# A change to a kernel

A Trainium2 kernel in raw Bass. Each change is traced through the code before it is run; then its result is given, and at the end why.

## The inputs

From the reference program:

~~~python
D_MODEL = 1024
BATCH = 1
SEQ = 256
DEPTH = 2
N_MIXERS = 2
Q_BLOCK = 128
ROPE_THETA = 10000.0
NORM_EPS = 1e-6
DIFF_HEAD_DIM = 64
DIFF_HEADS = D_MODEL // (2 * DIFF_HEAD_DIM)
DIFF_QK_WIDTH = DIFF_HEADS * 2 * DIFF_HEAD_DIM
DIFF_V_DIM = 2 * DIFF_HEAD_DIM
DIFF_V_WIDTH = DIFF_HEADS * DIFF_V_DIM
MLA_NOPE = 128
MLA_ROPE = 64
MLA_QK_DIM = MLA_NOPE + MLA_ROPE
MLA_V = 128
MLA_HEADS = D_MODEL // MLA_V
MLA_Q_LORA = 3 * D_MODEL // 8
MLA_KV_LORA = D_MODEL // 4
MLA_A_WIDTH = MLA_Q_LORA + MLA_KV_LORA + MLA_ROPE
N_GROUPS = 8
EXPERTS_PER_GROUP = 8
N_EXPERTS = N_GROUPS * EXPERTS_PER_GROUP
TOP_K = 2
EXPERT_FF = D_MODEL // 4
DEPTH_2 = 1
HEAD_DIM = 64
N_HEADS_SWA = D_MODEL // (2 * HEAD_DIM)
N_KV_SWA = max(1, N_HEADS_SWA // 4)
N_HEADS_FOX = D_MODEL // (2 * HEAD_DIM)
WINDOW = 128
BLOCK = 128
D_FF = ((8 * D_MODEL // 3 + 127) // 128) * 128
CONV_WIDTH = 3
EPS = 1e-6
NEG = -1e30
Q_A = N_HEADS_SWA * HEAD_DIM
KV_A = N_KV_SWA * HEAD_DIM
F_B = N_HEADS_FOX
def setup_inputs(seed=0):
    out = dict(first_inputs(seed))
    for name, value in second_inputs(seed + 1).items():
        if name != "x":
            out[name + "_2"] = value
    return out
def setup_inputs(seed=0):
    import zlib
    import numpy as np
    out = dict(_drawn_inputs(seed))
    spreads = {}
    factors = {'diff_lambda_k2': 4.106,
     'mla_q_a_norm': 5.603,
     'mla_kv_a_norm': 2.992,
     'mla_q_norm': 7.694,
     'mla_k_norm': 5.313,
     'moe_b_group': 3.882,
     'moe_b_expert': 3.93,
     'b_ada_2': 3.371,
     'g_attn_2': 7.717,
     'b_f_2': 3.42,
     'sinks_2': 170.309,
     'g_mlp_2': 4.803,
     'conv_b_2': 8.0}
    for name, (base, spread) in spreads.items():
        noise = np.random.default_rng([zlib.crc32(name.encode()), seed]).standard_normal(out[name].shape)
        drawn = base * np.exp(spread * noise) if base else spread * noise
        out[name] = __import__('jax').numpy.asarray(drawn.astype(out[name].dtype))
    for name, factor in factors.items():
        out[name] = (out[name] * factor).astype(out[name].dtype)
    return out
~~~

## The kernel

This version passes the check below. Parts that the changes do not touch are left out, as marked.

~~~python
import math
from contextlib import ExitStack
import numpy as np
import concourse.bass as bass
from concourse import mybir
ALU = mybir.AluOpType
ACT = mybir.ActivationFunctionType
F32 = mybir.dt.float32
I32 = mybir.dt.int32
AX = mybir.AxisListType.X
P = 128
S = 256
TT = S // P
D = 1024
DC = D // P
EPS = 1e-6
NEG = -1e30
FAR = -NEG
NB = 512
RING = 12
UNIT = 2048
# ... lines 22 to 25 left out
PER = 4
# ... lines 27 to 37 left out
HEADS = 8
ROT = 64
MLA_Q, MLA_KV, MLA_QK, NOPE = 384, 256, 192, 128
DFF = 2816
LAMBDA_INIT = 0.8 - 0.6 * math.exp(0.0)
WINDOW = 128
# ... lines 44 to 46 left out
    def __init__(self, experts, cap):
        self.experts, self.cap, self.step = experts, cap, experts * (cap + 1)
PAIR, QUAD = Kind(2, CAP), Kind(4, NARROW)
# ... lines 50 to 53 left out
    rows = [j // k.cap * (k.cap + 1) + j % k.cap for k in (PAIR, QUAD)]
# ... lines 55 to 74 left out
    diagonal, earlier = np.where(k <= q, q - k, FAR), np.where(q + P - k < WINDOW, q + P - k, FAR)
    dist = np.concatenate([diagonal, earlier, diagonal], 1)
    before = (np.arange(P)[:, None] < np.arange(P)[None, :]).astype(np.float32)
# ... lines 78 to 82 left out
def build(nc, t, out):
    with ExitStack() as ctx:
        def sb(name, shape, dt=F32):
            return ctx.enter_context(nc.sbuf_tensor(name, shape, dt))
        class Signal:
            def __init__(self, handle, base=0):
                self.sem, self.base = handle, base
# ... lines 90 to 94 left out
        def shared(kind, total):
            if kind not in counted_up:
                counted_up[kind] = [ctx.enter_context(nc.semaphore(kind)), 0]
            signal = Signal(*counted_up[kind])
            counted_up[kind][1] += total
            return signal
        X = sb("X", [P, TT, D])
# ... lines 102 to 104 left out
        A = sb("A", [P, 8192])
# ... lines 106 to 114 left out
        ident, ones, before = at["ident"], at["ones"], at["before"]
# ... lines 116 to 121 left out
        gains2 = sb("gains2", [P, 2, DC])
# ... lines 123 to 128 left out
        cond_c = small[:, 44:52]
# ... lines 130 to 138 left out
        modc = sb("modc", [P, 4, DC])
        eb = pT[:, 0:2 * FF].rearrange("p (b n) -> p b n", b=2)
        modrow = sb("modrow", [P, NB])
# ... lines 142 to 144 left out
        bank = [ctx.enter_context(nc.psum_tensor(f"bank{i}", [P, NB], F32)) for i in range(8)]
        mod_dram = nc.dram_tensor("mod_scratch", (6 * D,), F32, kind="Internal").ap()
        loaded = sem("loaded")
        unit_full = [sem(f"unit_full{i}") for i in range(RING + EXTRA)]
        unit_done = sem("unit_done")
        dve_step, pool_step = sem("dve_step"), sem("pool_step")
        class Steps:
            def __init__(self, signal):
                self.count_sem, self.n, self.eng = signal, 0, None
            def done(self, ins):
                self.n += 1
                ins.then_inc(self.count_sem.sem, 1)
                self.eng.wait_ge(*self.count_sem(self.n))
# ... lines 158 to 171 stand in the diff
            first = [RING + 2, RING + 3, RING, RING + 1] + from_ring[0:11] + [RING + 4, RING + 5, RING + 6, from_ring[11]]
# ... lines 173 to 177 left out
        def slot(u):
            s = units[u][2]
            if s < RING:
                return ring[:, s, :]
            s -= RING
            return BC[:, s * UNIT:(s + 1) * UNIT] if s < IN_BC else A[:, (s - IN_BC) * UNIT:(s - IN_BC + 1) * UNIT]
# ... lines 184 to 190 stand in the diff
        class Stage:
            tensor = vector = scalar = gpsimd = sync = staticmethod(lambda eng: None)
        def norm_stage(tile_ready, gain, shift=None, extra=(), late_root=False):
# ... lines 194 to 293 left out
        def keep_warm(pe, b, width, times=1):
            for _ in range(times):
                nc.tensor.matmul(bank[b][:, 0:width], ident, konst[:, P:P + width], start=True, stop=True)
        class OutStage:
            def __init__(self, blocks, add_to, heads_norm=None, gain=None):
                self.blocks, self.add_to, self.heads_norm, self.gain = blocks, add_to, heads_norm, gain
                self.summed, self.added = shared("block_summed", 2), shared("block_added", 2 * TT)
                self.turned = shared("turn_done", 4)
                self.out_v, self.out_a = shared("turn_out_v", TT), shared("turn_out_a", TT)
# ... lines 303 to 337 left out
            def product(self, pe, n):
                for u, view, cn, _ in self.blocks[n][1]:
# ... lines 340 to 345 left out
                    i.then_inc(unit_done.sem, 1)
            def add(self, dve, tt, n):
# ... lines 348 to 354 stand in the diff
            def tensor(self, pe, i, heads_ready):
                if self.heads_norm:
                    if i == HEADS - 1:
                        self.turn_heads(pe, 0, 0, heads_ready)
                    if i == HEADS + 2:
                        self.turn_heads(pe, 0, 1, heads_ready)
                    counts = (2, 2, 0, 2, 2, 2, 1, 1)
                else:
                    if i == HEADS:
                        self.turn_heads(pe, 0, 0, heads_ready)
                        self.turn_heads(pe, 0, 1, heads_ready)
                    counts = (0, 2, 2, 2, 2, 2, 2, 2)
                if i >= HEADS:
                    self.pieces(pe, sum(counts[:i - HEADS]), sum(counts[:i - HEADS + 1]))
                if i == 2 * HEADS - 1:
                    self.turn_heads(pe, 1, 0, heads_ready)
                    self.left = sum(counts)
# ... lines 372 to 374 left out
            def scalar(self, act, i):
                if i == (HEADS - 1 if self.heads_norm else HEADS):
                    self.evac_heads(act, 0, 0)
                if i == 2 * HEADS - 1:
                    self.evac_heads(act, 1, 0)
            def vector(self, dve, i):
                if self.heads_norm:
                    if i in (HEADS - 2, 2 * HEADS - 2):
                        self.heads_norm(dve, i // HEADS, 0)
                    if i == HEADS + 1:
                        self.heads_norm(dve, 0, 1)
                if i == (HEADS + 2 if self.heads_norm else HEADS):
                    self.evac_heads(dve, 0, 1)
                if i == 2 * HEADS - 1:
                    self.add(dve, 0, 0)
# ... lines 390 to 393 left out
        def project_stage(name, ready, lhs, blocks, evac, fold=None, sbanks=(0, 1, 2, 3), turn_next=None, parted=None,
# ... lines 395 to 399 left out
            def last_unit(n):
                return blocks[n][1][-1][0]
            def tensor(pe):
                for n, (w, parts) in enumerate(blocks):
                    if n >= 2:
                        pe.wait_ge(*copied(2 * (n - 1)))
                    total = sum(p[2] for p in parts)
                    for tiles in ([(0,), (1,)] if n == 0 else [(0, 1)]):
                        if n == 0 and not column:
                            ready(pe, tiles[0])
                        seen = 0
                        for u, view, cn, keep in parts:
                            split = parted if parted and n == 0 and tiles[0] == 0 and seen == 0 else None
                            if split:
                                pe.wait_ge(*split(16))
                            else:
                                unit_here(pe, u)
                            for tt in tiles:
                                for c in range(cn):
                                    if split and c == cn // 2:
                                        unit_here(pe, u)
                                    if n == 0 and column:
                                        column(pe, tt, seen + c)
                                    if turn_next and n == 0 and tt == 0 and seen + c == total - 2:
                                        turn_next(pe)
                                    i = nc.tensor.matmul(ps(n, tt)[:, 0:w], lhs(seen + c, tt), view(slot(u))[:, c, :],
                                                         start=(seen + c == 0), stop=(seen + c == total - 1))
                            seen += cn
                            if tiles[-1] == 1:
                                i.then_inc((unit_done if not keep else kept[0]).sem, 1)
            kept = [sem(name + "_kept")] if any(p[3] for b in blocks for p in b[1]) else [None]
# ... lines 431 to 436 left out
            def block_ready(eng, n):
# ... lines 438 to 444 stand in the diff
                    for tt in range(TT):
                        evac(eng, n, tt, ps(n, tt)[:, 0:w]).then_inc(copied.sem, 1)
                    if fold:
                        fold(eng, n)
            st.tensor, st.drain, st.copied = tensor, drain, copied
            return st
        def square_units(w, ncols, order="(p c)", kc=DC, per=4, col0=0, nb=NB):
            src = w.rearrange("(p c) n -> p c n", c=kc) if order == "(p c)" else w.rearrange("(c p) n -> p c n", p=P)
            blocks = []
            for n0 in range(0, ncols, nb):
                wd = min(nb, ncols - n0)
                parts = []
                for c0 in range(0, kc, per):
                    cn = min(per, kc - c0)
                    def view(a, wd=wd, cn=cn):
                        return a[:, 0:cn * wd].rearrange("p (c n) -> p c n", c=cn)
                    u = plan(view, src[:, c0:c0 + cn, col0 + n0:col0 + n0 + wd])
# ... lines 462 to 468 stand in the diff
            turned, out_v, out_a = (shared("turn_done", len(fills)), shared("turn_out_v", by_scalar.count(False)),
# ... lines 470 to 472 left out
# ... lines 473 to 478 stand in the diff
                        fill_ready(pe, f)
                    for k, (src, w, dst, scale) in enumerate(fill):
                        for tt in range(TT):
                            i = nc.tensor.transpose(bank[bank0 + f % 2][0:w, k * S + tt * P:k * S + (tt + 1) * P],
                                                    src(tt), ident)
                    i.then_inc(turned.sem, 1)
# ... lines 485 to 500 left out
            def vector(dve):
                evac(dve, False)
            def scalar(act):
                evac(act, True)
            def done(eng):
                eng.wait_ge(*out_v(by_scalar.count(False)))
                eng.wait_ge(*out_a(by_scalar.count(True)))
# ... lines 508 to 510 left out
        def attention_stage(name, ready, heads, scale, bias, out, filler=None, mix=False, sink=0, squares=None,
# ... lines 512 to 530 left out
            def tensor(pe):
# ... lines 532 to 554 left out
                def sum_v(i):
                    tt, h, w = place(i)
                    pe.wait_ge(*copied(i + 1))
                    if i >= 1:
                        pe.wait_ge(*stored(i))
# ... lines 560 to 566 left out
# ... lines 567 to 581 stand in the diff
                        beside.tensor(pe, i + 1)
# ... lines 583 to 585 left out
            def heads_out(eng, tt, g):
                if heads_ready:
                    heads_ready(eng, tt, g)
                else:
                    eng.wait_ge(*stored(HEADS * tt + 4 * g + 4))
# ... lines 591 to 648 left out
            def scalar(act):
# ... lines 650 to 661 left out
                def copy(i):
# ... lines 663 to 666 left out
                    nc.scalar.activation(turned_p[:, i % 3, 0:outs * w], turn_bank[:, 0:outs * w],
                                         ACT.Copy).then_inc(copied.sem, 1)
                exps(0)
                exps(1)
                for i in range(items):
# ... lines 672 to 679 stand in the diff
                        act.wait_ge(*stored(i))
                        squares(act, i - 1)
                    out.scalar(act, i)
                if squares:
                    act.wait_ge(*stored(items))
                    squares(act, items - 1)
            def done(eng):
                eng.wait_ge(*stored(items))
# ... lines 688 to 729 left out
        first = sem("first")
# ... lines 731 to 802 left out
        def rope_vector(dve):
            for n in range(4):
                for tt in range(TT):
# ... lines 806 to 811 left out
                    t1 = rot1[:, 0, :].rearrange("p (g d) -> p g d", d=ROT)
                    t2 = rot1[:, 1, :].rearrange("p (g d) -> p g d", d=ROT)
                    rotate(dve, x, None, ROT, 8, n // 2, tt, t1, t2)
# ... lines 815 to 821 stand in the diff
# ... lines 822 to 825 left out
        jobs = []
# ... lines 827 to 829 left out
        def t1_ready(pe):
# ... lines 831 to 874 stand in the diff
# ... lines 875 to 878 left out
        def a1_ready(pe):
            t1.ready(pe)
            pe.wait_ge(*set_up(1))
            pe.wait_ge(*p1.copied(12))
# ... lines 883 to 907 left out
        o1 = OutStage(square_units(t["diff_w_out"][0], D, order="(c p)"), add_x, sub_norm, subln)
# ... lines 909 to 915 stand in the diff
# ... lines 916 to 935 left out
# ... lines 936 to 941 stand in the diff
# ... lines 942 to 985 left out
            def first_of(dst, values, top):
# ... lines 987 to 989 left out
# ... lines 990 to 998 stand in the diff
                block(2, 24, PAIR, PAIR)
                block(3, 30, PAIR, QUAD)
# ... lines 1001 to 1006 stand in the diff
# ... lines 1007 to 1011 left out
# ... lines 1012 to 1024 stand in the diff
# ... lines 1025 to 1027 left out
                for tt in range(TT):
# ... lines 1029 to 1035 stand in the diff
                        for tt in range(TT):
# ... lines 1037 to 1073 left out
                def block(b, m, kind, following, i=None):
# ... lines 1075 to 1081 left out
                    for part in range(2):
                        for q in range(n):
                            here(u0 + part * n + q)
                        next(g).then_inc(unit_done.sem, n)
                    if i is not None or b > 0:
                        share_out(b - 1)
                        last = add_rows(i is None and b == 1)
# ... lines 1089 to 1095 stand in the diff
                                         stop=True).then_inc(replicated.sem, 1)
# ... lines 1097 to 1107 left out
                    next(g).then_inc(unit_done.sem, n)
# ... lines 1109 to 1113 left out
                for k in range(2):
# ... lines 1115 to 1121 stand in the diff
                        block(i * PER + (4 + j), 36 + 12 * j, QUAD, QUAD, i)
# ... lines 1123 to 1358 left out
            def scalar(act):
# ... lines 1360 to 1373 left out
                def copy_hidden(rows):
                    return nc.scalar.activation(hidT[:, :, 0:rows],
                                                HID[:, 0:2 * P].rearrange("p (c n) -> p c n", c=2)[:, :, 0:rows], ACT.Copy)
# ... lines 1377 to 1384 stand in the diff
                        tokens(b + 1)
                    act.wait_ge(*after_down(m, kind))
                    nc.scalar.activation(yrow[:, NB:D], SIDE[1][:, :], ACT.Copy).then_inc(rows_a.sem, 1)
# ... lines 1388 to 1400 left out
            def sync(sp):
# ... lines 1402 to 1409 stand in the diff
                    n = kind.experts
# ... lines 1411 to 1417 left out
                def load_fixed(m):
                    expert, part = m // 12 * PER + m % PER, m % 12 // PER
                    load(m, (gate_w, up_w, down_w)[part], expert)
# ... lines 1421 to 1432 stand in the diff
                sp.wait_ge(*ordered(1))
# ... lines 1434 to 1445 left out
                pool.dma_start(tables, later["experts"]).then_inc(table_in.sem, 16)
# ... lines 1447 to 1460 left out
                eng.wait_ge(*added(2 * (tt + 1)))
# ... lines 1462 to 1468 stand in the diff
        def a1_left(eng):
            a1.ready(eng)
# ... lines 1471 to 1477 stand in the diff
# ... lines 1478 to 1504 left out
        q_l = A[:, 0:3072].rearrange("p (t h d) -> p t h d", t=TT, h=HEADS)
# ... lines 1506 to 1511 left out
        def copy_kv(eng, n, tt, ps):
# ... lines 1513 to 1516 left out
            return nc.scalar.activation(v_l[:, tt, 2 * n:2 * n + 2, :], kv[:, :, NOPE:], ACT.Copy, scale=r)
# ... lines 1518 to 1523 stand in the diff
# ... lines 1524 to 1527 left out
        def q_left(pe, tt):
            pe.wait_ge(*pq.copied(8))
# ... lines 1530 to 1545 left out
        pkv = project_stage("pkv", q_left, lambda c, tt: cT[:, 3 + c, tt * P:(tt + 1) * P], kv_blocks, copy_kv,
                            lambda act, n: heads_scalar(act, (8 + 2 * n, 9 + 2 * n)))
# ... lines 1548 to 1554 left out
        def heads_vector(dve):
# ... lines 1556 to 1561 stand in the diff
# ... lines 1562 to 1580 left out
        def l_turn(name, x, k, **how):
            jobs = []
            for h in range(HEADS):
# ... lines 1584 to 1590 stand in the diff
            pool.wait_ge(*n2.rooted(TT))
            nc.gpsimd.memset(BC[ROT:P, 16 * S:32 * S], 0.0).then_inc(pe_zeroed.sem, 1)
        def l_turned(pe):
# ... lines 1594 to 1633 stand in the diff
# ... lines 1634 to 1636 left out
        def z_unit(col):
            return plan(wide_unit, in_src[:, :, col:col + 2 * P])
        z_blocks = square_units(t["w_in_2"], 264, col0=VB + 2 * P)
        z_blocks.append((2 * P, [(z_unit(VB), wide_unit, DC, False)]))
        kv_unit = z_unit(KA)
# ... lines 1642 to 1645 left out
        pz = project_stage("pz", n3.tile, hT_lhs, z_blocks, copy_z, turn_next=lambda pe: n3.turn(pe, 1),
# ... lines 1647 to 1653 stand in the diff
# ... lines 1654 to 1674 left out
        class ForgetKeys:
            def tensor(self, pe, i):
                if i < 4:
# ... lines 1678 to 1683 stand in the diff
            def scalar(self, act, i):
                if i == 0:
                    channels_evac(act, 5)
            def vector(self, dve, i):
                if i == 2:
                    channels_evac(dve, 6)
            def keys_ready(self, pe, h):
                if h == SWA_PAIRS:
                    z_left(pe, 5)
                if h == SWA_PAIRS + 2:
# ... lines 1694 to 1700 stand in the diff
# ... lines 1701 to 1724 left out
        def forget_vector(dve):
            dve.wait_ge(*pz.copied(2))
            dv.done(nc.vector.tensor_tensor(f_raw, z[:, :, FB:FB + HEADS],
                                            f_bias.unsqueeze(1).broadcast_to([P, TT, HEADS]), ALU.add))
# ... lines 1729 to 1743 stand in the diff
# ... lines 1744 to 1820 left out
            pool.dma_start(gate_bias[k], t["b_ada_2"][m * D:(m + 1) * D].partition_broadcast(P)).then_inc(gate_in[k].sem, 16)
# ... lines 1822 to 1831 left out
# ... lines 1832 to 1838 stand in the diff
        down_src = t["w_down_2"].rearrange("(c p) n -> p c n", p=P)
        up_units = [[plan(lambda a: a.rearrange("p (c n) -> p c n", c=DC), up_src[:, :, c0 + j * 256:c0 + (j + 1) * 256])
# ... lines 1841 to 1908 left out
        def mlp_scalar(act):
# ... lines 1910 to 1916 stand in the diff
# ... lines 1917 to 1990 left out
        def _(pool):
# ... lines 1992 to 2003 left out
# ... lines 2004 to 2009 stand in the diff
        @block.scalar
        def _(act):
# ... lines 2012 to 2024 left out
# ... lines 2025 to 2030 stand in the diff
# ... lines 2031 to 2033 left out
# ... lines 2034 to 2039 stand in the diff
            last_scalar(act)
        @block.vector
        def _(dve):
            dv.eng = dve
            nc.vector.memset(pT[:, 0:NB], 0.0).then_inc(cleared.sem, 1)
# ... lines 2045 to 2050 left out
            close_vector_late(dve, o1, m1.norm)
# ... lines 2052 to 2057 stand in the diff
            a2.vector(dve)
            close_vector_late(dve, o2, m2.norm)
            m2.vector(dve)
            close_vector_ahead(dve, m2, n3)
# ... lines 2062 to 2067 stand in the diff
        def _(pe):
# ... lines 2069 to 2089 left out
            m2.tensor(pe)
# ... lines 2091 to 2096 stand in the diff
INPUTS = ["x", "attn_norm", "ffn_norm", "diff_w_in", "diff_q_norm", "diff_k_norm", "diff_lambda_q1",
# ... lines 2098 to 2118 left out
~~~

## The check

Each version is built for the chip and then run in the instruction-level simulator with its race detector on. The run must end, and the outputs must be finite and agree with the reference within bounds. A version can fail by a data race, a semaphore race, a deadlock, NaN or inf, wrong values, a read of memory that it has not written, or a refusal by the build. The simulator fills memory that was never written with NaN and refuses most reads of bytes that still belong to an earlier tile.

## Change 1, to the kernel above

~~~diff
--- before.py
+++ after.py
@@ -158,14 +158,18 @@
         dv, po = Steps(dve_step), Steps(pool_step)
         units = []
         cursor, filled, held = [0], [0] * (RING + EXTRA), [None] * (RING + EXTRA)
-        def take(s, view=None, src=None):
+        multiplied = []
+        def take(s, view=None, src=None, spread=None):
             filled[s] += 1
             units.append((view, src, s, filled[s], held[s]))
-            held[s] = len(units) - 1
-            return held[s]
-        def plan(view, src):
+            multiplied.append((multiplied[-1] if multiplied else 0) + (spread is None))
+            held[s] = unit_done(multiplied[-1]) if spread is None else spread
+            return len(units) - 1
+        def plan(view, src, spread=None):
             cursor[0] += 1
-            return take((cursor[0] - 1) % RING, view, src)
+            return take((cursor[0] - 1) % RING, view, src, spread)
+        def done_with(u):
+            return unit_done(multiplied[u])
         def plan_experts():
             base = len(units)
             from_ring = [(cursor[0] + k) % RING for k in range(RING)]
@@ -184,7 +188,7 @@
         def load_unit(sp, u):
             view, src, s, nth, earlier = units[u]
             if earlier is not None:
-                sp.wait_ge(*unit_done(earlier + 1))
+                sp.wait_ge(*earlier)
             sp.dma_start(view(slot(u)), src).then_inc(unit_full[s].sem, 16)
         def unit_here(pe, u):
             pe.wait_ge(*unit_full[units[u][2]](16 * units[u][3]))
@@ -348,7 +352,7 @@
                 if tt == 0:
                     dve.wait_ge(*self.summed(n + 1))
                 else:
-                    dve.wait_ge(*unit_done(self.blocks[n][1][-1][0] + 1))
+                    dve.wait_ge(*done_with(self.blocks[n][1][-1][0]))
                 self.add_to(tt, n, bank[2 * (1 - tt) + n][:, :]).then_inc(self.added.sem, 1)
             def ready(self, eng, tt):
                 eng.wait_ge(*self.added(2 * (tt + 1)))
@@ -438,7 +442,7 @@
                 if n in kept_of:
                     eng.wait_ge(*kept[0](kept_of[n]))
                 else:
-                    eng.wait_ge(*unit_done(last_unit(n) + 1))
+                    eng.wait_ge(*done_with(last_unit(n)))
             def drain(eng):
                 for n, (w, parts) in enumerate(blocks):
                     block_ready(eng, n)
@@ -462,7 +466,7 @@
                     parts.append((u, view, cn, False))
                 blocks.append((wd, parts))
             return blocks
-        def turn_stage(name, ready, jobs, scalar_only=False, fill_ready=None, bank0=4):
+        def turn_stage(name, ready, jobs, scalar_only=False, fill_ready=None, bank0=4, between=None):
             st = Stage()
             fills = [jobs[i:i + 2] for i in range(0, len(jobs), 2)]
             by_scalar = [scalar_only or f % 2 == 1 for f in range(len(fills))]
@@ -473,6 +477,8 @@
             def tensor(pe):
                 ready(pe)
                 for f, fill in enumerate(fills):
+                    if between:
+                        between(pe, f)
                     if f >= 2:
                         left(pe, f - 2)
                     if fill_ready:
@@ -567,15 +573,13 @@
                 for i in range(ahead):
                     score(i)
                 if filler:
-                    filler.tensor(pe, 0)
+                    filler.tensor(pe, DC - 1, DC)
                 if beside:
                     beside.tensor(pe, 0)
                 for i in range(items):
                     turn(i)
                     if i + ahead < items:
                         score(i + ahead)
-                    if filler and i + 1 < HEADS:
-                        filler.tensor(pe, i + 1)
                     if filler and i == HEADS + 2:
                         filler.bank_read(pe)
                     if beside:
@@ -672,8 +676,8 @@
                     copy(i)
                     if i + 2 < items:
                         exps(i + 2)
-                    if filler and i < HEADS:
-                        filler.scalar(act, i)
+                    if filler and i == HEADS:
+                        filler.scalar(act)
                     if beside:
                         beside.scalar(act, i)
                     if squares and i >= 1:
@@ -815,7 +819,10 @@
                     dve.wait_ge(*p1_rs(j + 1))
                     r = stat[:, 80 + 8 * (j % 2):88 + 8 * (j % 2)].unsqueeze(2).broadcast_to([P, 8, ROT])
                     dv.done(nc.vector.tensor_tensor(x, t1, r, ALU.mult))
+                    if j == 5:
+                        cond1.vector(dve, 2)
             nc.vector.tensor_copy(stat[:, 8:9], stat[:, 64:65]).then_inc(p1_qk.sem, 1)
+            cond1.vector(dve, DC - 2)
         def rope_gpsimd(pool):
             for j in range(8):
                 pool.wait_ge(*p1_ss(j + 1))
@@ -831,44 +838,54 @@
             pe.wait_ge(*p1_qk(1))
         t1 = turn_stage("t1", t1_ready, jobs)
         class Conditioning:
-            def __init__(self, g0, g1, heads, at_bank):
-                self.bank = bank[at_bank]
+            def __init__(self, g, at_bank, spread=DC):
+                self.g, self.bank, self.units, self.spread = g, bank[at_bank], [], spread
+                self.copied, self.stored = shared("mod_copied", 1), shared("mod_stored", 16)
+                self.formed, self.n = shared("mod_formed", spread), 0
+            def plan(self, n):
                 w = t["w_ada_2"].rearrange("(p c) n -> p c n", c=DC)
-                total = g1 - g0
-                self.jobs = [[] for _ in range(heads)]
-                self.copied = shared("mod_copied", total)
-                self.stored = shared("mod_stored", 16 * total)
-                self.total, self.g0 = total, g0
-                for k in range(total * DC):
-                    g, c = g0 + k // DC, k % DC
-                    u = plan(lambda a: a, w[:, c, g * UNIT:(g + 1) * UNIT])
-                    self.jobs[k * heads // (total * DC)].append((g, c, u))
-            def tensor(self, pe, h):
-                for g, c, u in self.jobs[h]:
-                    if c == 0 and g > self.g0:
-                        pe.wait_ge(*self.copied(g - self.g0))
-                    unit_here(pe, u)
+                for c in range(len(self.units), len(self.units) + n):
+                    self.units.append(plan(lambda a: a, w[:, c, self.g * UNIT:(self.g + 1) * UNIT],
+                                           self.formed(c + 2) if c < self.spread - 1 else None))
+            def vector(self, dve, n):
+                for c in range(self.n, self.n + n):
+                    u = self.units[c]
+                    unit_here(dve, u)
+                    if c == 0:
+                        i = nc.vector.tensor_scalar(slot(u), slot(u), cond_c[:, 0:1], None, ALU.mult)
+                    else:
+                        dve.wait_ge(*self.formed(c))
+                        i = nc.vector.scalar_tensor_tensor(out=slot(u), in0=slot(u), scalar=cond_c[:, c:c + 1],
+                                                           in1=slot(self.units[c - 1]), op0=ALU.mult, op1=ALU.add)
+                    i.then_inc(self.formed.sem, 1)
+                self.n += n
+            def tensor(self, pe, first, last):
+                for c in range(first, last):
+                    u = self.units[c]
+                    if c == self.spread - 1:
+                        pe.wait_ge(*self.formed(self.spread))
+                        rows = ones[:, 0:32]
+                    else:
+                        unit_here(pe, u)
+                        rows = cond_c[:, c:c + 1].broadcast_to([P, 32])
                     for q in range(4):
-                        i = nc.tensor.matmul(self.bank[32 * q:32 * q + 32, :], cond_c[:, c:c + 1].broadcast_to([P, 32]),
-                                             slot(u)[:, q * NB:(q + 1) * NB], start=(c == 0), stop=(c == DC - 1))
+                        i = nc.tensor.matmul(self.bank[32 * q:32 * q + 32, :], rows, slot(u)[:, q * NB:(q + 1) * NB],
+                                             start=(c == self.spread - 1), stop=(c == DC - 1))
                     i.then_inc(unit_done.sem, 1)
-            def scalar(self, act, h):
-                for g, c, u in self.jobs[h]:
-                    if c < DC - 1:
-                        continue
-                    j = g - self.g0
-                    act.wait_ge(*unit_done(u + 1))
-                    if g > 0:
-                        act.wait_ge(*self.stored(16 * j))
-                    nc.scalar.activation(modrow[:, :], self.bank[:, :], ACT.Copy).then_inc(self.copied.sem, 1)
-                    act.wait_ge(*self.copied(j + 1))
-                    act.dma_start(mod_dram[g * UNIT:(g + 1) * UNIT].rearrange("(q n) -> q n", q=4),
-                                  modrow[0:P:32, :]).then_inc(self.stored.sem, 16)
+            def scalar(self, act):
+                act.wait_ge(*done_with(self.units[-1]))
+                if self.g > 0:
+                    act.wait_ge(*self.stored(0))
+                nc.scalar.activation(modrow[:, :], self.bank[:, :], ACT.Copy).then_inc(self.copied.sem, 1)
+                act.wait_ge(*self.copied(1))
+                act.dma_start(mod_dram[self.g * UNIT:(self.g + 1) * UNIT].rearrange("(q n) -> q n", q=4),
+                              modrow[0:P:32, :]).then_inc(self.stored.sem, 16)
             def bank_read(self, eng):
-                eng.wait_ge(*self.copied(self.total))
+                eng.wait_ge(*self.copied(1))
             def ready(self, eng):
-                eng.wait_ge(*self.stored(16 * self.total))
-        cond1 = Conditioning(0, 1, HEADS, 3)
+                eng.wait_ge(*self.stored(16))
+        cond1, cond2, cond3 = Conditioning(0, 3), Conditioning(1, 3, 6), Conditioning(2, 3)
+        cond1.plan(DC)
         def diff_head(h):
             def part(m):
                 a, b = m * ROT, (m + 1) * ROT
@@ -909,7 +926,7 @@
         a1 = attention_stage("a1", a1_ready, [diff_head(h) for h in range(HEADS)], ROT ** -0.5, causal_bias, o1,
                              filler=cond1, mix=True, squares=sub_squares,
                              heads_ready=lambda eng, tt, g: eng.wait_ge(*n_out(2 * tt + g + 1)))
-        def moe(layer, name, x_ready, x_free, rows_free, slots_free, filler, after_norm=None,
+        def moe(layer, name, x_ready, x_free, rows_free, slots_free, early, after_norm=None,
                 last_vector=None):
             st = Stage()
             nrm = norm_stage(x_ready, gains[:, 1, layer, :], late_root=True)
@@ -936,6 +953,7 @@
             f_v, f_diagonal, f_replicated = sem(name + "_f_v"), sem(name + "_f_diagonal"), sem(name + "_f_replicated")
             gate_w, up_w, down_w = (t["moe_w_gate"][layer], t["moe_w_up"][layer], t["moe_w_down"][layer])
             base = plan_experts()
+            base_done = multiplied[base] - 1
             hot = A[:, 4096:4352].rearrange("p (t n) -> p t n", t=TT)
             share = A[:, 4352:4608]
             share_2 = A[:, 4608:4864]
@@ -990,9 +1008,9 @@
                 dv.done(nc.vector.scalar_tensor_tensor(out=dst, in0=seen, scalar=1.0, in1=equal,
                                                        op0=ALU.is_equal, op1=ALU.mult))
             def after_gates(m, kind):
-                return unit_done(m + (base + 2 * kind.experts))
+                return unit_done(m + (base_done + 2 * kind.experts))
             def after_down(m, kind):
-                return unit_done(m + (base + 3 * kind.experts))
+                return unit_done(m + (base_done + 3 * kind.experts))
             def first_blocks(block):
                 block(0, 0, QUAD, QUAD)
                 block(1, 12, QUAD, PAIR)
@@ -1001,6 +1019,8 @@
             def first_col(b):
                 return (0, QUAD.step, PAIR_COL, PAIR_COL + PAIR.step)[b] if b < 4 else QUAD_COL + (b - 4) * QUAD.step
             def tensor(pe):
+                def stand_in(times):
+                    keep_warm(pe, 1, NB, times)
                 pe.wait_ge(*table_in(48))
                 def logit(tt, c):
                     return nc.tensor.matmul(LOGITS[:, tt * 72:(tt + 1) * 72], hT_lhs(c, tt), router_w[:, c, :],
@@ -1012,13 +1032,11 @@
                 for c in range(DC // 2, DC):
                     nrm.column(pe, 0, c)
                     logit(0, c)
-                filler.tensor(pe, 0)
                 for c in range(DC):
                     nrm.column(pe, 1, c)
                     i = logit(1, c)
                 i.then_inc(logits.sem, 1)
-                for k in range(1, 6):
-                    filler.tensor(pe, k)
+                stand_in(4)
                 pe.wait_ge(*picked(1))
                 nc.tensor.matmul(COUNTS[:, 0:E], before, both[:, 0, :], start=True, stop=True)
                 nc.tensor.matmul(COUNTS[:, E:2 * E], ones, both[:, 0, :], start=True, stop=False)
@@ -1029,7 +1047,6 @@
                     i = nc.tensor.matmul(TOTALS[0:E, E:E + 8], both[:, tt, :], ones[:, 0:8], start=(tt == 0),
                                          stop=(tt == TT - 1))
                 i.then_inc(counted.sem, 1)
-                filler.tensor(pe, 6)
                 def gather(b):
                     pe.wait_ge(*one_hot(b + 1))
                     for c in range(DC):
@@ -1089,7 +1106,6 @@
                         if following is None:
                             last.then_inc(last_share.sem, 1)
                     if i is None and b == 0:
-                        filler.bank_read(pe)
                         pe.wait_ge(*diagonal(1))
                         nc.tensor.matmul(bank[0][:, :], ones, col_diag.rearrange("p k t s -> p (k t s)"), start=True, stop=True)
                         nc.tensor.matmul(bank[1][:, :], ones, weight_diag.rearrange("p k t s -> p (k t s)"), start=True,
@@ -1115,7 +1131,6 @@
                     i = nc.tensor.matmul(RANKS[:, (k + 1) * E:(k + 2) * E], ranks[:, 140 + k:141 + k].broadcast_to([E, P]),
                                          ident[0:E, 0:E], start=True, stop=True)
                 i.then_inc(rank_spread.sem, 1)
-                filler.tensor(pe, 7)
                 first_blocks(block)
                 with pe.Fori(0, LOOPED) as i:
                     for j in range(PER):
@@ -1377,8 +1392,6 @@
                 def block(b, m, kind, following, i=None):
                     act.wait_ge(*after_gates(m, kind))
                     nc.scalar.activation(eb[:, 0, :], GATE[:, 0:FF], ACT.Exp, scale=-1.0).then_inc(exped.sem, 1)
-                    if i is None and b == 0:
-                        filler.scalar(act, 7)
                     act.wait_ge(*h_turned(b + 1))
                     copy_hidden(P).then_inc(hT_ready.sem, 1)
                     if following is not None:
@@ -1402,8 +1415,10 @@
                 def load(m, w, expert, i=None):
                     u = base + m
                     s, earlier = units[u][2], units[u][4]
-                    if earlier is not None:
-                        sp.wait_ge(*unit_done(earlier + 1 if i is None else i * (12 * PER) + (earlier + 1)))
+                    if earlier is not None and i is None:
+                        sp.wait_ge(*earlier)
+                    elif earlier is not None:
+                        sp.wait_ge(earlier[0], i * (12 * PER) + earlier[1])
                     expert_src = w[bass.ds(expert, 1), :, :].rearrange("e (p c) n -> p (e c n)", p=P)
                     sp.dma_start(slot(u), expert_src).then_inc(unit_full[s].sem, 16)
                 def load_block(m, kind, numbers, parts=(0, 1, 2), i=None):
@@ -1421,12 +1436,19 @@
                 rows_free(sp)
                 load_fixed(16)
                 load_fixed(17)
-                for m, free in slots_free:
+                ring_first = list(range(4, 4 + early))
+                at_once = [slots_free[0:2], slots_free[2:]]
+                for m, free in at_once[0]:
+                    free(sp)
+                    load_fixed(m)
+                for m in ring_first:
+                    load_fixed(m)
+                for m, free in at_once[1]:
                     free(sp)
                     load_fixed(m)
                 x_free(sp)
                 load_fixed(15)
-                for m in range(4, 15):
+                for m in range(4 + early, 15):
                     load_fixed(m)
                 for m in range(18, 24):
                     load_fixed(m)
@@ -1462,7 +1484,6 @@
             st.tensor, st.vector, st.scalar, st.gpsimd, st.sync = tensor, vector, scalar, gpsimd, sync
             st.product, st.add, st.ready = product, add, tile_done
             return st
-        cond2 = Conditioning(1, 2, 8, 1)
         m1_base = len(units)
         def scored_by(stage, maps, item):
             return lambda eng: eng.wait_ge(*stage.scored(maps * (item + 1)))
@@ -1471,7 +1492,7 @@
             eng.wait_ge(*n_sq(TT * HEADS))
         first_half, second_half = scored_by(a1, 2, HEADS + 3), scored_by(a1, 2, 2 * HEADS - 1)
         m1 = moe(0, "m1", o1.ready, a1_left, t1.ready,
-                 [(0, t1.ready), (1, t1.ready), (2, first_half), (3, second_half)], cond2)
+                 [(0, t1.ready), (1, t1.ready), (2, first_half), (3, second_half)], 8)
         m1_units = (m1_base, m1_base + 3 * E)
         n2 = norm_stage(m1.ready, gains[:, 0, 1, :], late_root=True)
         A_WIDTH = MLA_Q + MLA_KV + ROT
@@ -1518,6 +1539,7 @@
         pq = project_stage("pq", lambda pe, tt: t3.ready(pe), lambda c, tt: cT[:, c, tt * P:(tt + 1) * P],
                            square_units(t["mla_w_qb"][0], 1536, kc=3, per=3, nb=2 * MLA_QK), copy_q,
                            lambda act, n: heads_scalar(act, (2 * n, 2 * n + 1)))
+        cond2.plan(4)
         kv_src = t["mla_w_kvb"][0].rearrange("(p c) n -> p c n", c=2)
         kv_blocks = []
         for n in range(2):
@@ -1556,6 +1578,7 @@
             for tt in range(TT):
                 nc.vector.tensor_copy(k_l[:, tt, :, NOPE:], hn[:, tt, MLA_Q + MLA_KV:A_WIDTH].unsqueeze(1)
                                       .broadcast_to([P, HEADS, ROT])).then_inc(l_pe.sem, 1)
+            cond2.vector(dve, 2)
             dve.wait_ge(*l_pe(2))
             n = L_HEADS
             t1_, t2_ = (a[:, 1536:1536 + n * ROT].rearrange("p (h d) -> p h d", h=n) for a in l_spare)
@@ -1584,7 +1607,14 @@
                 jobs.append((lambda tt, h=h: x[:, tt, h, 0:NOPE], P, nopeT[:, h, k, :], mla_gain[:, 5 + k:6 + k]))
                 jobs.append((lambda tt, h=h: x[:, tt, h, NOPE:], ROT, peT[0:ROT, h, k, :], None))
             return turn_stage(name, lambda pe: pe.wait_ge(*l_qk(8 * k + 8)), jobs, **how)
-        t4q = l_turn("t4q", q_l, 0, scalar_only=True)
+        def in_turns(pe, f):
+            if f == 0:
+                pe.wait_ge(*pkv.copied(8))
+            if f == 2:
+                cond2.tensor(pe, 5, 7)
+            if f == 3:
+                cond2.tensor(pe, 7, 8)
+        t4q = l_turn("t4q", q_l, 0, scalar_only=True, between=in_turns)
         t4k = l_turn("t4k", k_l, 1, bank0=6)
         def rotary_zero_gpsimd(pool):
             m1.ready(pool, 1)
@@ -1594,40 +1624,54 @@
             pe.wait_ge(*pe_zeroed(1))
             t4q.ready(pe)
             t4k.ready(pe)
+        def latents_ready(pe):
+            l_turned(pe)
+            cond2.bank_read(pe)
         def latent_head(h):
             pairs = [(lambda tt, x=x: x[:, h, 0, tt * P:(tt + 1) * P], lambda k0, k1, x=x: x[:, h, 1, k0:k1])
                      for x in (nopeT, peT)]
             return [pairs], lambda kt, m: v_l[:, kt, h, :]
+        cond2.plan(4)
         o2 = OutStage(square_units(t["mla_w_out"][0], D, order="(c p)"), add_x)
-        a2 = attention_stage("a2", l_turned, [latent_head(h) for h in range(HEADS)], MLA_QK ** -0.5, causal_bias, o2)
-        cond3 = Conditioning(2, 3, 8, 1)
+        a2 = attention_stage("a2", latents_ready, [latent_head(h) for h in range(HEADS)], MLA_QK ** -0.5, causal_bias, o2)
         m2_base = len(units)
         def rows_turned(eng):
             t4q.ready(eng)
             t4k.ready(eng)
         first_half_2, second_half_2 = scored_by(a2, 1, HEADS + 3), scored_by(a2, 1, 2 * HEADS - 1)
         m2 = moe(1, "m2", o2.ready, a2.ready, rows_turned,
-                 [(0, first_half_2), (2, first_half_2), (1, second_half_2), (3, second_half_2)], cond3, lambda pool: conditioning_gpsimd(pool),
+                 [(0, first_half_2), (2, first_half_2), (1, second_half_2), (3, second_half_2)], 8, lambda pool: conditioning_gpsimd(pool),
                  lambda dve: conditioning_vector(dve))
         m2_units = (m2_base, m2_base + 3 * E)
         mod_in, mod_ready = sem("mod_in"), sem("mod_ready")
         b_cols = stat[:, 256:288].rearrange("p (k c) -> p k c", k=4)
         MOD = (0, 1, 3, 4)
+        def load_columns(pool, k):
+            m = MOD[k]
+            pool.dma_start(modc[:, k, :], mod_dram[m * D:(m + 1) * D].rearrange("(p c) -> p c", c=DC)
+                           ).then_inc(mod_in.sem, 16)
+            pool.dma_start(b_cols[:, k, :], t["b_ada_2"][m * D:(m + 1) * D].rearrange("(p c) -> p c", c=DC)
+                           ).then_inc(mod_in.sem, 16)
         def conditioning_gpsimd(pool):
+            cond1.ready(pool)
+            cond2.ready(pool)
+            for k in range(3):
+                load_columns(pool, k)
+        def scale_column(k):
+            dv.done(nc.vector.tensor_scalar(modc[:, 2 * k + 1, :], modc[:, 2 * k + 1, :], 1.0, None, ALU.add))
+            return nc.vector.tensor_tensor(modc[:, 2 * k + 1, :], modc[:, 2 * k + 1, :], gains2[:, k, :], ALU.mult)
+        def conditioning_vector(dve):
+            dve.wait_ge(*mod_in(16 * 6))
+            dv.done(nc.vector.tensor_tensor(modc[:, 0:3, :], modc[:, 0:3, :], b_cols[:, 0:3, :], ALU.add))
+            scale_column(0).then_inc(mod_ready.sem, 1)
+            dve.wait_ge(*mod_ready(1))
+        def last_column_gpsimd(pool):
             cond3.ready(pool)
-            for k, m in enumerate(MOD):
-                pool.dma_start(modc[:, k, :], mod_dram[m * D:(m + 1) * D].rearrange("(p c) -> p c", c=DC)
-                               ).then_inc(mod_in.sem, 16)
-                pool.dma_start(b_cols[:, k, :], t["b_ada_2"][m * D:(m + 1) * D].rearrange("(p c) -> p c", c=DC)
-                               ).then_inc(mod_in.sem, 16)
-        def conditioning_vector(dve):
+            load_columns(pool, 3)
+        def last_column_vector(dve):
             dve.wait_ge(*mod_in(16 * 8))
-            dv.done(nc.vector.tensor_tensor(modc[:, :, :], modc[:, :, :], b_cols, ALU.add))
-            for k in range(2):
-                dv.done(nc.vector.tensor_scalar(modc[:, 2 * k + 1, :], modc[:, 2 * k + 1, :], 1.0, None, ALU.add))
-                i = nc.vector.tensor_tensor(modc[:, 2 * k + 1, :], modc[:, 2 * k + 1, :], gains2[:, k, :], ALU.mult)
-            i.then_inc(mod_ready.sem, 1)
-            dve.wait_ge(*mod_ready(1))
+            dv.done(nc.vector.tensor_tensor(modc[:, 3, :], modc[:, 3, :], b_cols[:, 3, :], ALU.add))
+            scale_column(1).then_inc(mod_ready.sem, 1)
         n3 = norm_stage(m2.ready, modc[:, 1, :], shift=modc[:, 0, :], extra=[(mod_ready, 1)])
         z = A[:, 0:TT * HYB_IN].rearrange("p (t n) -> p t n", t=TT)
         QA, KA, VA, QB, KB, VB, FB = 0, 512, 640, 768, 1280, 1792, 2304
@@ -1647,7 +1691,10 @@
                            column=n3.column)
         kT = BC[:, 0:6 * S].rearrange("p (j s) -> p j s", s=S)
         qT = BC[:, 6 * S:14 * S].rearrange("p (j s) -> p j s", s=S)
-        turned_units = [kv_unit] + [z_unit(col) for col in (QA, QA + 2 * P, QB, QB + 2 * P, KB, KB + 2 * P)]
+        turned_units = [kv_unit]
+        for col, n in zip((QA, QA + 2 * P, QB, QB + 2 * P, KB, KB + 2 * P), (3, 1, 2, 1, 1, 0)):
+            cond3.plan(n)
+            turned_units.append(z_unit(col))
         z_out_v, z_out_a = sem("z_out_v"), sem("z_out_a")
         def z_left(eng, f):
             eng.wait_ge(*(z_out_a if f % 2 else z_out_v)(f // 2 + 1))
@@ -1678,6 +1725,8 @@
                     f = 5 + i // 2
                     if i % 2 == 0:
                         z_left(pe, f - 4 if f == 5 else 4)
+                    if i == 0:
+                        cond3.bank_read(pe)
                     channel_block(pe, f, i % 2)
                 elif i < HEADS:
                     keep_warm(pe, 3, 2 * P)
@@ -1694,7 +1743,7 @@
                     z_left(pe, 6)
         forget_keys = ForgetKeys()
         def channels_evac(eng, f):
-            eng.wait_ge(*unit_done(turned_units[f] + 1))
+            eng.wait_ge(*done_with(turned_units[f]))
             ps = channel_bank(f)
             copy = (lambda dst, src: nc.scalar.activation(dst, src, ACT.Copy)) if f % 2 else nc.vector.tensor_copy
             pairs = ps[:, :].rearrange("p (j s) -> p j s", j=2)
@@ -1729,15 +1778,18 @@
             nc.vector.tensor_scalar(f_low, f_raw, 0.0, None, ALU.min)
             dv.done(nc.vector.tensor_scalar(f_abs, f_raw, -1.0, None, ALU.mult))
             nc.vector.tensor_tensor(f_abs, f_abs, f_raw, ALU.max).then_inc(fx.sem, 1)
+            cond3.vector(dve, 3)
             dve.wait_ge(*fx_exp(1))
             nc.vector.tensor_scalar(f_abs, f_abs, 1.0, None, ALU.add).then_inc(fx.sem, 1)
             dve.wait_ge(*fx_log(1))
             nc.vector.tensor_tensor(f_log, f_low, f_abs, ALU.subtract).then_inc(fx_ready.sem, 1)
             channels_evac(dve, 0)
+            cond3.vector(dve, 4)
             channels_evac(dve, 2)
             dve.wait_ge(*fx_sum(1))
             nc.vector.tensor_scalar(f_sum, bank[7][:, 0:TT * HEADS].rearrange("p (t h) -> p t h", t=TT), ROT ** 0.5, None,
                                     ALU.mult).then_inc(fx_col.sem, 1)
+            cond3.vector(dve, 1)
             dve.wait_ge(*fx_turned(1))
             nc.vector.tensor_copy(fT, bank[7][0:HEADS, 0:S]).then_inc(fx_rows.sem, 1)
             channels_evac(dve, 4)
@@ -1832,7 +1884,7 @@
         o3 = OutStage(square_units(t["w_out_2"], D, order="(c p)"), gated(0))
         a3 = attention_stage("a3", z_ready, [head_pair(h) for h in range(HEADS)], ROT ** -0.5, bias3, o3, sink=SWA_PAIRS,
                              turned_in=pT3, beside=forget_keys)
-        n4 = norm_stage(o3.ready, modc[:, 3, :], shift=modc[:, 2, :])
+        n4 = norm_stage(o3.ready, modc[:, 3, :], shift=modc[:, 2, :], extra=[(mod_ready, 2)])
         FB_ = DFF // P
         PAIRS = FB_ // 2
         up_src = t["w_up_2"].rearrange("(p c) n -> p c n", c=DC)
@@ -1910,7 +1962,7 @@
             for j in range(PAIRS):
                 for h in range(2):
                     n = 2 * j + h
-                    act.wait_ge(*unit_done(up_units[j][h] + 1))
+                    act.wait_ge(*done_with(up_units[j][h]))
                     if j >= 2:
                         act.wait_ge(*raw_used(n - 3))
                     nc.scalar.activation(raw[:, j % 2, h, :], bank[n % 4][:, :], ACT.Copy).then_inc(raw_copied.sem, 1)
@@ -2004,6 +2056,7 @@
             tables_gpsimd(pool)
             gate1_gpsimd(pool)
             bias_gpsimd(pool)
+            last_column_gpsimd(pool)
             n4.root(pool)
             gate2_gpsimd(pool)
             last_gpsimd(pool)
@@ -2025,6 +2078,7 @@
             pq.drain(act)
             pkv.drain(act)
             t4q.scalar(act)
+            cond2.scalar(act)
             t4k.scalar(act)
             a2.scalar(act)
             close_scalar(act, m2.norm)
@@ -2034,6 +2088,7 @@
             forget_scalar(act)
             for f in (1, 3):
                 channels_evac(act, f)
+            cond3.scalar(act)
             a3.scalar(act)
             close_scalar(act, n4)
             mlp_scalar(act)
@@ -2052,6 +2107,7 @@
             m1.vector(dve)
             close_vector_late(dve, m1, n2, first_added=False)
             fold_rope(1)
+            cond2.vector(dve, 4)
             t3.vector(dve)
             heads_vector(dve)
             t4k.vector(dve)
@@ -2062,6 +2118,7 @@
             forget_vector(dve)
             gate_vector(dve, 0)
             a3.vector(dve)
+            last_column_vector(dve)
             close_vector(dve, o3, n4)
             mlp_vector(dve)
         @block.tensor
@@ -2091,6 +2148,8 @@
             close_tensor_short(pe, m2, n3)
             pz.tensor(pe)
             channels_tensor(pe)
+            z_left(pe, 1)
+            cond3.tensor(pe, DC - 1, DC)
             a3.tensor(pe)
             close_tensor(pe, o3, n4)
             mlp_tensor(pe)
~~~

### Trace

1. The hunks, in order.
- `take`/`plan`: `multiplied` holds a running count of units that bump `unit_done`; `held[s]` becomes a signal pair; `done_with` is new.
- `load_unit`, `OutStage.add`, `block_ready`, `channels_evac`, `mlp_scalar`: waits go through those pairs.
- `turn_stage`: `between` hook.
- attention: filler matmul once, filler copy at item `HEADS`.
- `rope_vector`: `cond1.vector` 2 + 6 units.
- `Conditioning`: the vector engine sums units in ring slots; PE multiplies the sum; bank 3, `modrow`, `mod_formed`.
- `moe`: filler removed, `stand_in(4)` on bank 1, `base_done`, load order with `early`.
- `cond2` goes around `pkv`/`t4q`; `cond3` goes in among the z units.
- Modulation columns are split 3 + 1, `mod_ready` reaches 2, `n4` waits for 2; the engine programs gain the new calls.

2. Count of `unit_done`. p1 has six 512-wide blocks of two units (copied reaches 12), so 12 units, count 12, slots 0..11. `cond1.plan(8)`: c = 0..6 have `self.formed(c + 2)`, c = 7 has None, giving count 13. o1 adds four: 17. `base_done = multiplied[base] - 1` = 18 - 1 = 17. PE bumps in `tensor` once per unit multiplied: `filler.tensor(pe, DC - 1, DC)` runs only c = 7, before o1's pieces. The 13th increment is cond1's, 14 to 17 are o1's. `after_gates(m, kind)` is then 17 + m + 2·experts, as wanted.

3. Does a freed slot get overwritten too early? Unit c is last read by step c+1 as `in1=slot(self.units[c - 1])`. Step k (from 0) raises `formed` to k+1, so step c+1 raises it to c+2. First: unit 0 frees at 2. Middle: unit 3 at 5. Last spread: unit 6 at 8. Unit 7 frees by its matmul. Before step c the lines `unit_here(dve, u)` and `dve.wait_ge(*self.formed(c))` cover the load and the same-engine read after write, which the Trainium skill's VectorE page says program order does not cover. Both inputs are SBUF, from partition 0. PE at c = 7 waits `formed(8)`, which follows the load wait on the vector engine. Closed.

4. Shared bases. `mod_formed`: 0, 8, 14 for totals 8, 6, 8. `mod_copied`: 0, 1, 2. `mod_stored`: 0, 16, 32, so `self.stored(0)` for cond2 is 16: cond1's store has left `modrow`. No later conditioning can add before an earlier one is complete, as one vector program runs them in turn.

5. cond1 progress. Units 12..19 load once p1 units 0..7 are done. At j = 5 the vector engine needs units 0 and 1; after the loop, 2..7, which need p1's blocks 0..3, already needed by rope itself. PE waits `formed(8)` after the first scores. ACT at item 8 has `copy(8)` and `exps(10)` ahead of `filler.scalar`; PE's `bank_read` at item 10 comes after it has issued those turns and scores. No cycle. `cond_c` is now read by the vector engine at j = 5; its writer and the vector program's lines before rope are left out, and only PE's `set_up(1)` in `a1_ready` is printed. Open.

6. moe loads. `from_ring[0:8]` are slots 0..7, cond1's, thus `early` = 8 and m = 4..11. Their waits are formed 2..8 and `unit_done` 13, all met near the start of a1, before `first_half`. m = 12..14 and 18 use o1's slots. Range `4 + early..14` leaves none out or twice. In the loop, `earlier[1]` belongs to an expert unit, so `i * 48 + earlier[1]` is the old form with the new count.

7. `stand_in`: PE writes bank 1, [P, 512], from `konst[:, 128:640]`. The old filler held bank 1 from an earlier point until block 0, so no other use falls between; the next write there is PE's own `weight_diag`. konst's width is in left-out lines; the table has at least ident, ones, before and 384 of `dist`, if they share it. Likely enough.

8. cond2, spread 6. Ring indices after m1: pa 0..3, pq 4..7, cond2 8..11, kv 12..13 (two, from `for n in range(2)`), cond2 14..17, o2 18..21. Units 4, 5 reuse pa's 2, 3; 6, 7 reuse pq's 0, 1; o2's last two reuse cond2 0, 1 with formed 2, 3. None waits on a later event. Units 0..4 are uncounted, 5, 6, 7 counted between kv and o2; PE runs them inside t4q, after pkv and before a2. At c = 5 `start` is true with `ones`; 6 and 7 accumulate, `stop` at 7. Four outputs sit in four quadrants, so the zero regions are separate by the Trainium skill's PSUM page.

9. Bank 3 around cond2: `pkv.copied(8)` (four blocks, two tiles) is waited at f = 0. ACT copies after `t4q.scalar`; t4q has 8 fills, so the PE hook at f = 3 is not behind that copy. `latents_ready` adds `cond2.bank_read` before a2. For m2, `from_ring[0:8]` are indices 10..17: all cond2 or kv, freed before o2. Good.

10. cond3 in the ring: z 0, 1; VB 2; kv 3; c0..c2 4..6; QA 7; c3 8; QA2 9; c4, c5 10, 11; QB 12; c6 13; QB2 14; c7 15; KB 16; KB2 17. Counted order: kv, QA, QA2, QB, QB2, c7, KB, KB2. PE order: `channels_tensor` (blocks 0..4, since `ForgetKeys` takes 5 and 6), cond3, then a3. They agree. c7's load waits for kv, channel block 0. KB waits formed 2. `cond3.vector(1)` therefore needs only block 0, ahead of `evac(4)`. No deadlock. `z_left(pe, 1)` empties the bank before, and `cond3.bank_read` at i = 0 stands before block 5, which shares the bank of block 1.

11. Columns. g covers 2048 values: m = 0, 1 in g 0; m = 2, 3 in g 1; m = 4, 5 in g 2. k = 0..2 (m 0, 1, 3) need cond1 and cond2, both waited; k = 3 needs cond3, waited. Gate 0 would be m = 2, behind `cond2.ready` in the pool program; gate 2 follows cond3's wait. Can the wait for 96 on `mod_in` be met by DMAs 7 and 8? They follow `cond3.ready`, which follows `formed(8)`, made after `conditioning_vector` had passed 96 on the vector engine. Ordered. `scale_column(1)` gives `mod_ready` 2, and `n4` waits for 2.

12. Weighing. No printed line yields a fault. The riskiest new access is the vector engine's in-place sum over ring slots, closed by `self.formed(c + 2)` as the slot's free signal. Among what remains unseen are the ordering of `cond_c` for the vector engine (a race if missing) and any old `u + 1` wait in left-out lines. The forecast is a pass, with a race the next likeliest.

Verdict before the run: it passes the check (chance of passing: 75 in 100).

### Result

The version passed the check. It also gave the right result on a Trainium2 chip.

## Why change 1 passed

A near version failed with a data race:

~~~text
PsumBankConflict: PSUM bank conflict (core 0): PE WRITE(bank3) and the earlier Activation READ(bank3) both use PSUM bank 3, partitions 0-31, and nothing orders them: the earlier instruction is Activation instruction #516 and engine PE is only synchronized with Activation instructions through #515.
Prior Instruction I-2983 : ACT Activation wait:S[unit_done]>=423 out=[dt.float32@BC_set+1536:[[10240, 128], [1, 512]]] in=[dt.float32@bank3_set:[[512, 128], [1, 512]], 0, 1, 0] func=ActivationFunctionType.Copy  update:S[z_out_a]++1
[cut]
~~~

From that version to this one:

~~~diff
--- before.py
+++ after.py
@@ -581,5 +581,5 @@
                     if i + ahead < items:
                         score(i + ahead)
-                    if filler and i == HEADS + 1:
+                    if filler and i == HEADS + 2:
                         filler.bank_read(pe)
                     if beside:
@@ -677,5 +677,5 @@
                     if i + 2 < items:
                         exps(i + 2)
-                    if filler and i == 0:
+                    if filler and i == HEADS:
                         filler.scalar(act)
                     if beside:
@@ -1733,5 +1733,4 @@
             def scalar(self, act, i):
                 if i == 0:
-                    cond3.scalar(act)
                     channels_evac(act, 5)
             def vector(self, dve, i):
@@ -2090,4 +2089,5 @@
             for f in (1, 3):
                 channels_evac(act, f)
+            cond3.scalar(act)
             a3.scalar(act)
             close_scalar(act, n4)
@@ -2149,4 +2149,5 @@
             pz.tensor(pe)
             channels_tensor(pe)
+            z_left(pe, 1)
             cond3.tensor(pe, DC - 1, DC)
             a3.tensor(pe)
~~~

The near version broke at bank 3, just before a3. `Conditioning(2, 3)` sums into bank 3, and the near version's message shows channel block 1 being copied out of that same bank: an Activation Copy that waits `unit_done`, writes `BC` at 1536 (= 6·S, the start of `qT`) and raises `z_out_a`. That is `channels_evac` with f = 1.

In the near version PE went from `channels_tensor(pe)` directly to `cond3.tensor(pe, DC - 1, DC)`. The only printed wait on that evacuation, `z_left(pe, f - 4 if f == 5 else 4)`, came later, inside a3. PE was therefore synchronized only through #515, and #516 could still be reading.

This version puts `z_left(pe, 1)` between the two, that is a wait for `z_out_a` at 1 (f // 2 + 1 = 1), raised by that very copy. On the far side, `cond3.bank_read(pe)` at i = 0 keeps block 5 off the bank until ACT has copied the bank into `modrow`.

The rule is the Trainium skill's PSUM page: two engines on one bank and quadrant must be separated by a semaphore. The checker's message enforces it. The near version's effect on a chip is not run.

The trace in hindsight. The forecast was right. Step 10 decided it: `z_left` empties the bank before cond3's matmul and `bank_read` guards it afterwards.

One false step, 4: "as one vector program runs them in turn". That holds only for `mod_formed`. `mod_copied` and `mod_stored` are raised from ACT, which runs cond1, cond2 and cond3 in program order and waits `self.stored(0)`, 16 for cond2 and 32 for cond3.

Step 12 ranked the slot sum riskiest, though the near version broke at bank 3.

Step 5 left the writer of `cond_c` open, step 7 guessed konst's width ("Likely enough"), step 8's kv plan loop and step 11's gate index rested on left-out lines, and step 12 left old `u + 1` waits open; the simulator pass settles these for the checker.

To carry over. When a matmul is inserted between existing stages and borrows a PSUM bank, find the last engine that reads that bank and check that PE waits for that read before the new write, not only at the old next use.
